# A change to a kernel

A Trainium2 kernel in raw Bass. Each change is traced through the code before it is run; then its result is given, and at the end why.

## The inputs

From the reference program:

~~~python
D_MODEL = 1024
BATCH = 1
SEQ = 512
DEPTH = 2
GRID_W = 64
CTX_LEN = 256
N_MIXERS = 2
RMS_EPS = 1e-6
RW_HEAD = 64
RW_WIDTH = D_MODEL
RW_HEADS = RW_WIDTH // RW_HEAD
W_LORA = 64
A_LORA = 64
RW_IN_COLS = 4 * RW_WIDTH + 2 * (W_LORA + A_LORA)
RW_MIX_COLS = 3 * RW_WIDTH + 2 * (W_LORA + A_LORA)
GN_EPS = 64e-5
DA_HEADS = 8
DA_HEAD = 64
DA_VHEAD = 2 * DA_HEAD
DA_QW = DA_HEADS * 2 * DA_HEAD
DA_VW = DA_HEADS * DA_VHEAD
DA_GW = DA_VW
DA_IN_COLS = 2 * DA_QW + DA_VW + DA_GW
SUBLN_EPS = 1e-5
ROPE_THETA = 10000.0
ROPE_FREQS = DA_HEAD // 4
Q_BLOCK = 128
N_A = (DEPTH + 1) // 2
N_B = DEPTH // 2
HEAD_DIM = 64
N_HEADS_MOBA = 6
N_HEADS_DIL = 6
N_HEADS_MEM = 4
D_MOBA = N_HEADS_MOBA * HEAD_DIM
D_DIL = N_HEADS_DIL * HEAD_DIM
D_MEM = N_HEADS_MEM * HEAD_DIM
D_MIX = D_MOBA + D_DIL + D_MEM
D_IN = 4 * D_MOBA + 4 * D_DIL + 2 * D_MEM
N_MEM = 256
MOBA_BLOCK = 256
MOBA_TOPK = 3
MOBA_Q_CHUNK = 32
DIL_PATTERNS = ((128, 1), (512, 4), (2048, 16))
EPS = 1e-6
def setup_inputs(seed=0):
    out = dict(first_inputs(seed))
    for name, value in second_inputs(seed + 1).items():
        if name != "x":
            out[name + "_2"] = value
    return out
def setup_inputs(seed=0):
    import zlib
    import numpy as np
    out = dict(_drawn_inputs(seed))
    spreads = {}
    factors = {'norm_g': 6.221,
     'rw_w2': 8.0,
     'rw_a0': 7.242,
     'rw_a2': 7.408,
     'rw_gn_g': 45.395,
     'rw_gn_b': 42.481,
     'da_qn': 8.0,
     'da_kn': 8.0,
     'da_lam': 8.0,
     'da_subln': 64.0,
     'mem_2': 2.775,
     'norm_g_2': 8.0,
     'mem_norm_g_2': 25.204,
     'qk_g_2': 8.0}
    for name, (base, spread) in spreads.items():
        noise = np.random.default_rng([zlib.crc32(name.encode()), seed]).standard_normal(out[name].shape)
        drawn = base * np.exp(spread * noise) if base else spread * noise
        out[name] = jnp.asarray(drawn.astype(out[name].dtype))
    for name, factor in factors.items():
        out[name] = (out[name] * factor).astype(out[name].dtype)
    return out
~~~

## The kernel

This version passes the check below. Parts that the changes do not touch are left out, as marked.

~~~python
from contextlib import ExitStack
import math
import numpy as np
import concourse.bass as bass
from concourse import mybir
ALU = mybir.AluOpType
ACT = mybir.ActivationFunctionType
F32 = mybir.dt.float32
F32R = mybir.dt.float32r
AX = mybir.AxisListType
NCTX, NLAT, NT = 256, 512, 768
NEG = -1.0e30
DECAY = math.exp(-0.5)
LAM_INIT = 0.8 - 0.6 * math.exp(-0.3)
NSLOT = 4
PCOLS = {}
_n = 0
for _name, _w in (("cs", 16), ("ada_b", 48), ("norm_g", 16), ("mu", 26), ("kk", 8), ("ka", 8), ("rk", 8),
                  ("gn_g", 8), ("gn_b", 8), ("a0", 16), ("qn", 1), ("kn", 1), ("subln", 1), ("ng2", 16),
                  ("mng2", 16), ("qkg", 12), ("lam", 256)):
    PCOLS[_name] = (_n, _w)
    _n += _w
NPAR = _n
CCOLS = {}
# ... lines 25 to 28 left out
NCON = _n
RCOLS = {"tri": (0, 512), "msk": (512, 512), "lvl": (1024, 2 * 6 * 128)}
NRC = 1024 + 1536
ACOLS = {"rot1": (0, 128), "rot2": (128, 128), "cos1": (256, 768), "sin1": (1024, 768)}
NAC = 1792
BCOLS = {"rot2": (0, 128), "cos2": (128, 512), "sin2": (640, 512), "mw1": (1152, 512), "mw2": (1664, 512)}
NBC = 2176
# ... lines 36 to 89 left out
class Prog:
    def __init__(self, nc, ctx):
        self.nc, self.ctx = nc, ctx
        self.q = {e: [] for e in ("pe", "act", "dve", "pool", "sp")}
        self.sem = {e: ctx.enter_context(nc.semaphore("s_" + e)) for e in self.q}
        self.n = {e: 0 for e in self.q}
        self.seen = {e: {} for e in self.q}
        self.slots = {}
    def wait(self, e, *toks):
        for t in toks:
            if t is None:
                continue
            if isinstance(t, list):
                self.wait(e, *t)
                continue
            s, v = t
            if self.seen[e].get(id(s), 0) < v:
                self.seen[e][id(s)] = v
                self.q[e].append(lambda eng, s=s, v=v: eng.wait_ge(s, v))
    def op(self, e, fn, *toks):
        self.wait(e, *toks)
        self.n[e] += 1
        s = self.sem[e]
        self.q[e].append(lambda eng: fn(eng).then_inc(s, 1))
        return (s, self.n[e])
    def quiet(self, e, fn, *toks):
        self.wait(e, *toks)
        self.q[e].append(fn)
    def dma(self, slot, dst, src, *toks, e="sp"):
        self.wait(e, *toks)
        if slot not in self.slots:
            self.slots[slot] = [self.ctx.enter_context(self.nc.semaphore("d_" + slot)), 0]
        r = self.slots[slot]
        r[1] += 16
        self.q[e].append(lambda eng, s=r[0]: eng.dma_start(dst, src).then_inc(s, 16))
        return (r[0], r[1])
    def last(self, e):
        return (self.sem[e], self.n[e]) if self.n[e] else None
    def play(self, e, eng):
        for f in self.q[e]:
            f(eng)
def build(nc, T):
    with ExitStack() as ctx:
        P = Prog(nc, ctx)
        body(nc, ctx, P, T)
        block = ctx.enter_context(nc.Block())
        @block.sync
        def _(e):
            P.play("sp", e)
        @block.gpsimd
        def _(e):
            P.play("pool", e)
        @block.scalar
        def _(e):
            P.play("act", e)
        @block.vector
        def _(e):
            P.play("dve", e)
        @block.tensor
        def _(e):
            P.play("pe", e)
def body(nc, ctx, P, T):
    def sb(c, name, cols):
        return c.enter_context(nc.sbuf_tensor(name, [128] + list(cols), F32))
    def pe(fn, *t):
        return P.op("pe", fn, *t)
    tables = [""]
    def act(out, in_, f, *t, scale=1.0, bias=0.0, accum=None):
        want = {ACT.Exp: "el", ACT.Ln: "el", ACT.Silu: "silu", ACT.Sigmoid: "sig", ACT.Tanh: "tanh"}.get(f)
        if want and want != tables[0]:
            tables[0] = want
            if want == "el":
                P.quiet("act", lambda e: e.preload_act_table_set("natural_log_exp_and_others"))
        if accum is None:
            return P.op("act", lambda e: e.activation(out, in_, f, bias=bias, scale=scale), *t)
        return P.op("act", lambda e: e.activation(out, in_, f, bias=bias, scale=scale, accum_out=accum), *t)
    def copy(e, out, in_, *t):
        if e == "act":
            return P.op("act", lambda g: g.activation(out, in_, ACT.Copy), *t)
        return P.op(e, lambda g: g.tensor_copy(out, in_), *t)
    def tt(e, out, a, b, o, *t):
        return P.op(e, lambda g: g.tensor_tensor(out, a, b, o), *t)
    def ts(e, out, a, s1, s2, o0, o1, *t):
        if o1 is None:
            return P.op(e, lambda g: g.tensor_scalar(out, a, s1, None, o0), *t)
        return P.op(e, lambda g: g.tensor_scalar(out, a, s1, s2, o0, o1), *t)
    def stt(out, a, s, b, o0, o1, *t):
        return P.op("dve", lambda g: g.scalar_tensor_tensor(out=out, in0=a, scalar=s, in1=b, op0=o0, op1=o1), *t)
    psum = ctx.enter_context(nc.psum_tensor("ps", [128, 8, 512], F32))
    bank_free = Banks()
    bank, bank2 = bank_free.take, bank_free.take2
    def mms(lst, *toks, skip=False):
        P.wait("pe", *toks)
        for k, (o, l, r, st, sp_) in enumerate(lst):
            f = lambda e, o=o, l=l, r=r, st=st, sp_=sp_: e.matmul(o, l, r, start=st, stop=sp_, skip_group_check=skip)
            if k == len(lst) - 1:
                return P.op("pe", f)
            P.quiet("pe", f)
    con = sb(ctx, "con", [NCON])
    par = sb(ctx, "par", [NPAR])
    t_con = P.dma("con", con[:, :], T["con"])
    t_par = P.dma("par", par[:, :], T["par"])
    P.t_in = [t_con, t_par]
    def C(name, a=0, n=None):
        o, w = CCOLS[name]
        return con[:, o + a:o + (w if n is None else a + n)]
    def Q(name, a=0, n=None):
        o, w = PCOLS[name]
        return par[:, o + a:o + (w if n is None else a + n)]
    ident, ones, blk = C("ident"), C("ones"), C("blk")
    EPS = {v: C("eps", k, 1) for k, v in enumerate((1e-6, 1e-5, 64e-5, 1e-12))}
    def transposes(lst, *toks):
        P.wait("pe", *toks)
        for k, (o, i) in enumerate(lst):
            f = lambda e, o=o, i=i: e.transpose(o, i, ident)
            if k == len(lst) - 1:
                return P.op("pe", f)
            P.quiet("pe", f)
    class Ring:
        now = None
        def __init__(self, c, name, n):
            self.buf, self.name, self.n, self.k = sb(c, name, [n, 8, 128]), name, n, 0
            self.free = [[P.last(e) for e in ("pe", "act", "dve", "pool")]] * n
            Ring.now = self
        def load(self, src):
            i = self.k % self.n
            self.k += 1
            return i, P.dma(f"{self.name}{i}", self.buf[:, i, :, :], src, self.free[i])
    sm = sb(ctx, "sm", [160])
    modcs = sb(ctx, "modc", [2, 24, 2])
# ... lines 220 to 222 left out
    def modulation(layer, done):
        modc, AB = modcs[:, layer], ABs[:, layer]
        R = Ring.now
        i = bank()
        P.wait("pe", bank_free[i], t_cs, t_con)
        for m in range(24):
            w, tw = R.load(T["ada"][layer, m])
# ... lines 230 to 235 left out
        bank_free[i] = [t1]
# ... lines 237 to 239 left out
    def rstd(src_sq, widths, R, lhs, eps, n, t_sq, *free, N=None):
        out = []
        for (a, b) in widths:
# ... lines 243 to 247 left out
            M = (src_sq[0] if N is None else N)[:, a:b]
            t3 = ts("dve", M, psum[:, i, 0:b - a], 0.5 / n, 0.5 * eps, ALU.mult, ALU.add, t1)
            bank_free[i] = [t3]
            t4 = tt("pool", M, M, R[:, a:b], ALU.mult, t2, t3)
            t5 = tt("pool", M, M, R[:, a:b], ALU.mult, t4)
            out.append(P.op("dve", lambda e, M=M, r=R[:, a:b]: e.scalar_tensor_tensor(
                out=r, in0=M, scalar=1.5, in1=r, op0=ALU.subtract, op1=ALU.mult, reverse0=True), t5))
        return out
    def spans(W):
        return [(0, 256), (256, 768)] if W == 768 else ([(0, 512)] if W == 512 else [(0, 256)])
    def normed(c, xT, W, hT, A, B, t_x, t_ab, tag, streams, *free):
        R = sb(c, "R" + tag, [W])
# ... lines 260 to 264 left out
        for k in range(8):
            for a, b, s in streams:
                t = stt(hT[:, k, a:b], xT[:, k, a:b], A(k, s), R[:, a:b], ALU.mult, ALU.mult, tr, t_ab, t_pe)
                if B is not None:
                    t = act(hT[:, k, a:b], hT[:, k, a:b], ACT.Identity, t, bias=B(k, s))
            last.append(t)
        return last
    def proj_cm(wsrc, hT, W, t_h, K=8):
        R = Ring.now
        w, tw = R.load(wsrc)
        res = []
        t = None
        for a, b in spans(W):
            i = bank()
            t = mms([(psum[:, i, 0:b - a], R.buf[:, w, k, :], hT[:, k, a:b], k == 0, k == K - 1) for k in range(K)],
                    tw, t_h, bank_free[i])
            res.append((i, a, b))
        R.free[w] = t
        return res, t
    def proj_tm(wsrc, hT, W, t_h, dst, e, *free):
        R = Ring.now
# ... lines 286 to 288 left out
        for n0 in range(0, W // 128, 4):
            n1 = min(W // 128, n0 + 4)
            i = bank()
            P.wait("pe", bank_free[i])
            for n in range(n0, n1):
                t = mms([(psum[:, i, 128 * (n - n0):128 * (n - n0) + 128], hT[:, k, 128 * n:128 * n + 128],
                          R.buf[:, w, k, :], k == 0, k == 7) for k in range(8)], tw, t_h)
            tc = copy(e, dst[:, n0:n1, :], psum[:, i, 0:128 * (n1 - n0)].rearrange("p (n c) -> p n c", c=128), t, *free)
            bank_free[i] = [tc]
            outs.append(tc)
        R.free[w] = t
        return outs
    def barrier():
        toks = [P.last(e) for e in ("pe", "act", "dve", "pool")]
        for e in P.q:
            P.wait(e, *toks)
    kit = Kit()
    kit.sb = sb
    kit.act = act
    kit.copy = copy
    kit.tt = tt
    kit.ts = ts
    kit.stt = stt
    kit.mms = mms
    kit.psum = psum
    kit.bank = bank
    kit.bank2 = bank2
    kit.bank_free = bank_free
# ... lines 317 to 339 left out
class Banks:
    def __init__(self):
        self.free = [[] for _ in range(8)]
        self.order = list(range(8))
    def __getitem__(self, i):
        return self.free[i]
    def __setitem__(self, i, toks):
        self.free[i] = toks
        self.order.append(i)
    def take(self):
        return self.order.pop(0)
    def take2(self):
        for i in self.order:
            j = i ^ 1
            if j in self.order:
                self.order.remove(i)
                self.order.remove(j)
                return min(i, j)
        raise RuntimeError("no two banks side by side")
def pace(*gens):
    left = [[0, n, g] for g, n in gens]
    while left:
        x = min(left, key=lambda x: (x[0] + 1) / x[1])
        x[0] += 1
        try:
            next(x[2])
        except StopIteration:
            left.remove(x)
def weave(*gens):
    gens = list(gens)
    while gens:
        for g in list(gens):
            try:
                next(g)
            except StopIteration:
                gens.remove(g)
class Kit:
    pass
def time_mix(nc, P, T, g_):
    sb, act, copy, tt, ts, stt, mms, psum = g_.sb, g_.act, g_.copy, g_.tt, g_.ts, g_.stt, g_.mms, g_.psum
    bank, bank_free, C, Q = g_.bank, g_.bank_free, g_.C, g_.Q
    ident, blk, modc, AB = g_.ident, g_.blk, g_.modcs[:, 0], g_.ABs[:, 0]
    transposes, rstd, spans, proj_cm, barrier = g_.transposes, g_.rstd, g_.spans, g_.proj_cm, g_.barrier
    t_con, t_par = g_.t_con, g_.t_par
    A = lambda k, s: AB[:, k, s:s + 1]
    B = lambda k, s: modc[:, k, s:s + 1]
# ... lines 386 to 389 left out
    xT = sb(cx, "xT0", [8, NT])
    t_x = P.dma("x", xT[:, :, :], T["x"], e="act")
    mods = {}
    weave(g_.modulation(0, mods))
# ... lines 394 to 398 left out
    w0b = sb(c, "w0b", [2, 1024])
    t_w2 = P.dma("lw2", lw2[:, :, :], T["lw2"])
    t_w0 = P.dma("w0b", w0b[:, :, :], T["w0b"])
    tl = sb(c, "tl", [NT])
    la = sb(c, "la", [NT])
# ... lines 404 to 407 left out
    kb = [sb(c, f"km{i}", [NT]) for i in range(2)]
    gbuf = [sb(c, f"gbuf{i}", [2, NT]) for i in range(2)]
    sqb = [sb(c, f"sqb{i}", [2, NT]) for i in range(1)] * 2
    sgb = [sb(c, f"sgb{i}", [1024]) for i in range(1)] * 2
    t_mu1 = ts("dve", omu[:, 0, :], Q("mu"), -1.0, 1.0, ALU.mult, ALU.add, t_par)
    t_mu2 = ts("dve", omu[:, 1, :], Q("mu"), 0.5, None, ALU.mult, None)
    t_zero = None
    for i in range(2):
        for cc in (0, 257, 770):
            t_zero = P.op("pool", lambda e, i=i, cc=cc: e.memset(pads[i][:, cc:cc + 1], 0.0))
    nmix = [0]
    padfree = [None, None]
    def mix(wsrc, mucol, dst, *free):
# ... lines 421 to 424 left out
        for (b, a, e_) in res:
            o = 1 if a == 0 else 2
            tp = copy("act", pad[:, a + o:e_ + o], psum[:, b, 0:e_ - a], t, t_zero, padfree[i])
            bank_free[b] = [tp]
        t1 = tt("dve", ss[:, 0:769], pad[:, 0:769], pad[:, 2:771], ALU.add, tp)
# ... lines 430 to 439 left out
    t_la = mix(T["rw_in"][33], 25, la)
    stored = []
    sfree = [None, None]
    sgfree = [None, None]
    M_ = {}
    def project(gp):
        u = gp % 2
        f = sfree[u]
        X = M_[gp] = {}
        X["k"] = mix(T["rw_in"][8 + gp], 8 + gp, kb[u], f)
        yield
        X["r"] = mix(T["rw_in"][gp], gp, s7[u][:, 2, :], f)
        yield
        X["v"] = mix(T["rw_in"][16 + gp], 16 + gp, s7[u][:, 4, :], f)
        yield
        res, t = proj_cm(T["rw_in"][24 + gp], hT, NT, t_h)
        for (i, a, b) in res:
            t = act(gbuf[u][:, 0, a:b], psum[:, i, 0:b - a], ACT.Silu, t, f)
            bank_free[i] = [t]
        X["g"] = t
        yield
    def post(gp):
        u = gp % 2
        X = M_[gp]
        S7, k = s7[u], kb[u]
        sq, rr = sqb[u][:, 0, :], sqb[u][:, 1, :]
        col = Q("kk", gp, 1)
        t = ts("dve", S7[:, 3, :], k[:, :], col, None, ALU.mult, None, X["k"], sfree[u])
        tq = act(sq, S7[:, 3, :], ACT.Square, t, P.last("dve"), P.last("pool"))
        yield
        t = rstd([sq], spans(NT), rr, blk, 1e-12, 1.0, tq)
        t_kk = tt("dve", S7[:, 3, :], S7[:, 3, :], rr, ALU.mult, t)
        yield
        tb = {}
        for d in range(2):
            bd, kd = S7[:, 0 if d == 0 else 5, :], S7[:, 1 if d == 0 else 6, :]
            for a, b in spans(NT):
                i = bank()
                t = mms([(psum[:, i, 0:b - a], lw2[:, 2 + d, 128 * gp:128 * gp + 128], la[:, a:b], True, True)],
                        t_w2, t_la, bank_free[i])
                ta = act(bd[:, a:b], psum[:, i, 0:b - a], ACT.Sigmoid, t, sfree[u], bias=Q("a0", 8 * d + gp, 1))
                bank_free[i] = [ta]
            t = ts("dve", kd, bd, -1.0, Q("ka", gp, 1), ALU.add, ALU.mult, ta)
            t_kd = stt(kd, kd, 1.0, k[:, :], ALU.add, ALU.mult, t, X["k"])
            tb[d] = (t_kd, stt(bd, bd, -1.0, S7[:, 3, :], ALU.mult, ALU.mult, ta, t_kk))
        yield
        bon = sq
        t = tt("dve", bon, S7[:, 1, :], S7[:, 6, :], ALU.add, tb[0][0], tb[1][0])
        t = stt(bon, bon, Q("rk", gp, 1), S7[:, 2, :], ALU.mult, ALU.mult, t, X["r"])
        for a, b in spans(NT):
            i = bank()
            t1 = mms([(psum[:, i, 0:b - a], blk, bon[:, a:b], True, True)], t, bank_free[i])
            t1 = tt("dve", gbuf[u][:, 1, a:b], psum[:, i, 0:b - a], S7[:, 4, a:b], ALU.mult, t1, X["v"], sfree[u])
            bank_free[i] = [t1]
        w = [tb[0], tb[1]]
        w = [tb[0][1], tb[1][1], t1, X["g"], X["v"], X["r"]]
        td = []
        for n in range(6):
            td.append(P.dma(f"st{n}", T["str"][gp, n], S7[:, :, 128 * n:128 * n + 128], *w))
        td.append(P.dma("sbg", T["bg"][gp], gbuf[u][:, :, :], *w))
        sfree[u] = td + [t1, tb[0][1], tb[1][1]]
        stored.extend(td)
        yield
    nsg = [0]
    def decays():
        for d in range(2):
            for n in range(6):
                u = nsg[0] % 2
                nsg[0] += 1
                for z in range(2):
                    i = bank()
                    t = mms([(psum[:, i, :], tl[:, 128 * n:128 * n + 128], lw2[:, d, 512 * z:512 * z + 512],
                              True, True)], t_w2, t_tl, bank_free[i])
                    t = tt("dve", sgb[u][:, 512 * z:512 * z + 512], psum[:, i, :], w0b[:, d, 512 * z:512 * z + 512],
                           ALU.add, t, t_w0, sgfree[0])
                    bank_free[i] = [t]
                t = act(sgb[u][:, :], sgb[u][:, :], ACT.Sigmoid, t)
                t = P.dma("sgst", T["sg"][d, n], sgb[u][:, :], t)
                sgfree[0] = t
                stored.append(t)
                yield
    weave(project(0))
    dg = decays()
    mg = g_.modulation(1, mods)
    for gp in range(8):
        fill = [(dg, 12), (mg, 25)] if gp == 0 else []
        if gp < 7:
            pace((post(gp), 4), (project(gp + 1), 4), *fill)
        else:
            weave(post(gp))
    P.t_mod = mods[1]
    barrier()
    c.close()
    c = ExitStack()
    rc = sb(c, "rc", [NRC])
    t_rc = P.dma("rc", rc[:, :], T["rc"])
    TRI = lambda d: rc[:, 256 * d:256 * d + 256]
    MSK = lambda d: rc[:, 512 + 256 * d:512 + 256 * d + 256]
    LVL = lambda d, l: rc[:, 1024 + (6 * d + l) * 128:1024 + (6 * d + l + 1) * 128]
    NL = 3
    ld = sb(c, "ld", [NL, 2, 2, 5, 128])
    sgl = sb(c, "sgl", [NL, 2, 256])
    oTs = sb(c, "oT", [2, 2, NT])
    trs_ = sb(c, "tr", [2, 2, 1792])
    inv = c.enter_context(nc.sbuf_tensor("inv", [128, 2, 2048], F32R))
    idr = c.enter_context(nc.sbuf_tensor("idr", [128, 128], F32R))
    t_idr = copy("dve", idr[:, :], ident, t_con)
    S = sb(c, "S", [2, 2, 2, 128])
    keep = sb(c, "keep", [3, 2, 2560])
    pcs = sb(c, "pcs", [3, 2, 4])
    K2 = {}
    for z in range(3):
        for d in range(2):
            o = 0
            for nm, w in (("rho", 256), ("Lb", 512), ("Lk", 512), ("kt", 256), ("bt", 256), ("vt", 256),
                          ("W1", 256), ("W2", 256)):
                K2[z, nm, d] = keep[:, z, d, o:o + w]
                o += w
    Ut2 = sb(c, "Ut", [2, 2, 256])
    F_ = [0, 1, 2, 3, 4, 5]
    B_ = [1, 0, 5, 4, 3, 2]
    hl = [(j, p) for j in range(2) for p in range(2)]
    X2 = {}
    hs = lambda ap, h: ap[:, 128 * h:128 * h + 128]
    b2 = lambda ap: ap.rearrange("p (q t) -> p q t", q=2)
    v4 = lambda ap: ap.rearrange("p (h t) -> p h t", h=4)
# ... lines 566 to 571 left out
    def fetch(u):
        g, m = divmod(u, 6)
        tile = (F_[m], B_[m])
        w = u % NL
        X = X2[u] = {}
        for d in range(2):
            a = 0 if d == 0 else 2
            src = T["str"][2 * g:2 * g + 2, tile[d], :, a:a + 5, :].rearrange("q p n t -> p q n t")
            f = readers.get(u - NL)
            t1 = P.dma(f"ld{w}{d}", ld[:, w, d].rearrange("p q n t -> p q (n t)"),
                       src.rearrange("p q n t -> p q (n t)"), stored, f)
            t2 = P.dma(f"sl{w}{d}", sgl[:, w, d, :], T["sg"][d, tile[d], :, 256 * g:256 * g + 256], f)
            X[d] = {"t_ld": t1, "t_sg": t2}
    t_osp = []
    def prepare(u):
# ... lines 587 to 590 left out
        w = u % NL
        pw = [P.last("pe"), P.last("dve"), P.last("act"), P.last("pool")]
        for d in range(2):
            X = x[d]
            X["tok"] = slice(128 * tile[d], 128 * tile[d] + 128)
            tr = trs_[:, u % 2]
            L5 = lambda nm, d=d: ld[:, w, d, :, {"b": 0, "kd": 1, "r": 2, "kk": 3, "v": 4}[nm] if d == 0 else
                                    {"r": 0, "kk": 1, "v": 2, "b": 3, "kd": 4}[nm], :]
            t_ld, t_sg = X["t_ld"], X["t_sg"]
            K_ = {nm: K2[z, nm, d] for nm in ("rho", "Lb", "Lk", "kt", "bt", "vt", "W1", "W2")}
            Pinv = at = tr[:, d, 0:256]
            AR = tr[:, d, 256:768].rearrange("p (q s t) -> p q s t", q=2, s=2)
            be, ka = tr[:, d, 768:1024], tr[:, d, 1024:1280]
            LKs = tr[:, d, 768:1280]
            LA = tr[:, d, 1280:1792]
            i = bank()
            t = mms([(psum[:, i, 256 * p:256 * p + 256], sgl[:, w, d, 128 * p:128 * p + 128], TRI(d),
                      True, True) for p in range(2)], t_sg, t_rc, bank_free[i])
            cum = psum[:, i, :].rearrange("p (q s t) -> p q s t", q=2, s=2)
            t1 = act(AR[:, :, 1, :], cum[:, :, 0, :], ACT.Exp, t, *pw)
            t2 = act(b2(Pinv), cum[:, :, 0, :], ACT.Exp, scale=-1.0)
            t3 = act(AR[:, :, 0, :], cum[:, :, 1, :], ACT.Exp)
            bank_free[i] = [t3]
            e0 = 63 if d == 0 else 0
            tpc = copy("pool", pcs[:, z, d, :].rearrange("p (q c) -> p q c", q=2), AR[:, :, 1, e0:128:64], t1, *pw)
            ta2 = tt("dve", AR[:, :, 0, :], AR[:, :, 0, :], L5("kk"), ALU.mult, t3, t_ld)
            ta1 = tt("dve", AR[:, :, 1, :], AR[:, :, 1, :], L5("r"), ALU.mult, t1, tpc, t_ld)
            tb = tt("pool", b2(be), b2(Pinv), L5("b"), ALU.mult, t2, t_ld, *pw)
            tk_ = tt("dve", b2(ka), b2(Pinv), L5("kd"), ALU.mult, t2, t_ld)
            X["tro"] = copy("pool", b2(K_["rho"]), AR[:, :, 1, :], ta1)
            i = bank()
            t = transposes([(psum[:, i, 128 * p:128 * p + 128], b2(be)[:, p, :]) for p in range(2)] +
                           [(psum[:, i, 256 + 128 * p:384 + 128 * p], b2(ka)[:, p, :]) for p in range(2)],
                           tb, tk_, bank_free[i])
            t4 = copy("act", K_["bt"], psum[:, i, 0:256], t)
            t5 = copy("act", K_["kt"], psum[:, i, 256:512])
            bank_free[i] = [t5]
            i = bank()
            t = transposes([(psum[:, i, 128 * p:128 * p + 128], AR[:, p, 0, :]) for p in range(2)] +
                           [(psum[:, i, 256 + 128 * p:384 + 128 * p], L5("v")[:, p, :]) for p in range(2)],
                           ta2, t_ld, bank_free[i])
            readers.setdefault(u, []).extend([t, ta1, ta2, tb, tk_])
            t6 = copy("act", at, psum[:, i, 0:256], t, tk_, tb)
            t7 = copy("act", K_["vt"], psum[:, i, 256:512])
            bank_free[i] = [t7]
            X.update(t7=t7, t6=t6)
            yield
            msk = MSK(d).rearrange("p (s t) -> p s t", s=2)
            got = []
            for which, src in ((0, be), (1, ka)):
                for j in range(2):
                    i = bank()
                    t = mms([(psum[:, i, 256 * p:256 * p + 256], b2(src)[64 * j:64 * j + 64, p, :],
                              AR[64 * j:64 * j + 64, p, :, :], True, True) for p in range(2)],
                            ta1, ta2, bank_free[i])
                    got.append((which, j, i, t))
            for which, j, i, t in got:
                pv = psum[:, i, :].rearrange("p (q s t) -> p q s t", q=2, s=2)
# ... lines 649 to 652 left out
                t = tt("dve", strict, pv[:, :, 0, :], msk[:, 0, :].unsqueeze(1).to_broadcast([128, 2, 128]),
                       ALU.mult, t)
                t_L = tt("dve", incl, pv[:, :, 1, :], msk[:, 1, :].unsqueeze(1).to_broadcast([128, 2, 128]),
                         ALU.mult)
                bank_free[i] = [t_L]
                if which == 0:
                    t_LA = t_L
            yield
            i = bank()
            t = mms([(psum[:, i, 64 * (2 * p + j):64 * (2 * p + j) + 64], hs(LKs, 2 * j + p),
                      K_["vt"][:, 64 * (2 * p + j):64 * (2 * p + j) + 64], True, True) for j, p in hl],
                    t_L, t7, bank_free[i])
            X["t_y0"] = copy("act", K_["W2"], psum[:, i, 0:256], t)
            bank_free[i] = [X["t_y0"]]
            X.update(LA=LA, at=at, K=K_, tpc=tpc, t_LA=t_LA)
            yield
    def invert(u):
        x = X2[u]
        pw = [P.last("pe"), P.last("dve"), P.last("act"), P.last("pool")]
        for d in range(2):
            X = x[d]
            D, E, Y, NTb = (inv[:, d, 512 * w:512 * w + 512] for w in range(4))
            LA, t_LA = X["LA"], X["t_LA"]
            lv = lambda l, d=d: LVL(d, l).unsqueeze(1).to_broadcast([128, 4, 128])
            idb = ident.unsqueeze(1).to_broadcast([128, 4, 128])
            t = tt("dve", v4(E), v4(LA), lv(0), ALU.mult, t_LA, *pw)
            X["t_e"] = tt("dve", v4(E), v4(E).bitcast(F32), idb, ALU.add, t)
            i = bank()
            t = mms([(psum[:, i, 128 * h:128 * h + 128], hs(E, h), idr[:, :], True, True) for h in range(4)],
                    X["t_e"], t_idr, bank_free[i])
            X["t_d"] = copy("act", D, psum[:, i, :], t)
            bank_free[i] = [X["t_d"]]
            X["t_n"] = tt("pool", v4(NTb), v4(LA), lv(1), ALU.mult, t_LA, *pw)
            X.update(D=D, E=E, Y=Y, NTb=NTb, lv=lv)
        yield
        for l in range(1, 6):
            for d in range(2):
                X = x[d]
                i = bank()
                t = mms([(psum[:, i, 128 * h:128 * h + 128], hs(X["NTb"], h), hs(X["D"], h), True, True)
                         for h in range(4)], X["t_n"], X["t_d"], bank_free[i])
                X["ty"] = copy("act", X["Y"], psum[:, i, :], t)
                bank_free[i] = [X["ty"]]
                if l < 5:
                    X["t_n"] = tt("pool", v4(X["NTb"]), v4(X["LA"]), X["lv"](l + 1), ALU.mult, t)
            yield
            for d in range(2):
                X = x[d]
                i = bank()
                td = mms([(psum[:, i, 128 * h:128 * h + 128], hs(X["E"], h), hs(X["Y"], h), True, True)
                          for h in range(4)], X["ty"], X["t_e"], bank_free[i])
                if l < 5:
                    i2 = bank()
                    te = mms([(psum[:, i2, 128 * h:128 * h + 128], hs(X["Y"], h), hs(X["E"], h), True, True)
                              for h in range(4)], bank_free[i2])
                X["t_d"] = tt("dve", X["D"], X["D"].bitcast(F32), psum[:, i, :], ALU.add, td)
                bank_free[i] = [X["t_d"]]
                if l < 5:
                    X["t_e"] = tt("dve", X["E"], X["E"].bitcast(F32), psum[:, i2, :], ALU.add, te)
                    bank_free[i2] = [X["t_e"]]
            yield
        for d in range(2):
            X = x[d]
            i = bank()
            t = mms([(psum[:, i, 128 * h:128 * h + 128], hs(X["D"], h), idr[:, :], True, True)
                     for h in range(4)], X["t_d"], bank_free[i])
            X["t_e"] = copy("act", X["E"], psum[:, i, :], t)
            bank_free[i] = [X["t_e"]]
            i = bank()
            t = mms([(psum[:, i, 128 * h:128 * h + 128], hs(X["LA"], h), hs(X["D"], h).bitcast(F32), True, True)
                     for h in range(4)], bank_free[i])
            idb = ident.unsqueeze(1).to_broadcast([128, 4, 128])
            t1 = tt("pool", v4(X["D"]), idb, v4(X["D"]).bitcast(F32), ALU.subtract, t)
            X["ty"] = tt("dve", X["Y"], X["D"].bitcast(F32), psum[:, i, :], ALU.add, t1)
            bank_free[i] = [X["ty"]]
        yield
        for d in range(2):
            X = x[d]
            i = bank()
            t = mms([(psum[:, i, 128 * h:128 * h + 128], hs(X["Y"], h), hs(X["E"], h), True, True)
                     for h in range(4)], X["ty"], X["t_e"], bank_free[i])
            X["t_e"] = tt("dve", X["LA"], X["E"].bitcast(F32), psum[:, i, :], ALU.add, t)
            bank_free[i] = [X["t_e"]]
        yield
        for d in range(2):
            X = x[d]
            W1, W2 = X["K"]["W1"], X["K"]["W2"]
            i = bank()
            t = mms([(psum[:, i, 64 * (2 * p + j):64 * (2 * p + j) + 64], hs(X["LA"], 2 * j + p),
                      W2[:, 64 * (2 * p + j):64 * (2 * p + j) + 64], True, True) for j, p in hl],
                    X["t_e"], X["t_y0"], bank_free[i])
            X["t_w2"] = copy("act", W2, psum[:, i, 0:256], t)
            bank_free[i] = [X["t_w2"]]
            i = bank()
            t = mms([(psum[64 * j:64 * j + 64, i, 128 * p:128 * p + 128],
                      X["at"][:, 64 * (2 * p + j):64 * (2 * p + j) + 64], hs(X["LA"], 2 * j + p), True, True)
                     for j, p in hl], X["t6"], bank_free[i])
            X["t_w1"] = copy("act", W1, psum[:, i, 0:256], t)
            bank_free[i] = [X["t_w1"]]
    def chain(u):
# ... lines 753 to 760 left out
        K_ = {(nm, d): K2[z, nm, d] for nm in ("rho", "Lb", "Lk", "kt", "bt", "vt", "W1", "W2") for d in range(2)}
        Ut = Ut2[:, u % 2]
        for s in range(2):
            half = (s, 1 - s)
            iu = bank()
            P.wait("pe", bank_free[iu])
            for d in range(2):
                r0 = 64 * half[d]
                w1 = b2(K_["W1", d])
                t_u = mms([(psum[r0:r0 + 64, iu, 128 * p:128 * p + 128], w1[:, p, r0:r0 + 64],
                            S[:, d, s_cur[d], p, :], True, True) for p in range(2)], x[d]["t_w1"], t_s[d])
            for d in range(2):
                r0 = 64 * half[d]
# ... lines 774 to 776 left out
            for d in range(2):
                r0 = 64 * half[d]
                if s == 0:
                    x[d]["io"] = bank()
                    P.wait("pe", bank_free[x[d]["io"]])
                io = x[d]["io"]
                x[d]["t_os"] = mms([(psum[:, io, 256 * s + 64 * p:256 * s + 64 * p + 64], S[:, d, s_cur[d], p, :],
                                     b2(K_["rho", d])[:, p, r0:r0 + 64], True, True) for p in range(2)],
                                   x[d]["tro"])
            yield
            for d in range(2):
# ... lines 788 to 792 left out
                for p in range(2):
                    o_ = psum[:, i, 128 * p:128 * p + 128]
                    cs = slice(128 * p, 128 * p + 128)
                    lst += [(o_, K_["kt", d][r0:r0 + 64, cs], K_["vt", d][r0:r0 + 64, cs], True, False),
                            (o_, K_["bt", d][r0:r0 + 64, cs], Ut[r0:r0 + 64, d, cs], False, True)]
                ts_ = mms(lst, x[d]["t_u"], bank_free[i])
                pc = b2(pcs[:, z, d, :])[:, :, half[d]:half[d] + 1]
# ... lines 800 to 810 left out
        for d in range(2):
            X = x[d]
            i = bank()
            lst = []
            for j, p in hl:
                o_ = psum[64 * j:64 * j + 64, i, 128 * p:128 * p + 128]
                cs = slice(64 * (2 * p + j), 64 * (2 * p + j) + 64)
                lst += [(o_, K_["vt", d][:, cs], hs(K_["Lk", d], 2 * j + p), True, False),
                        (o_, Ut[:, d, cs], hs(K_["Lb", d], 2 * j + p), False, True)]
            t = mms(lst, X["t_u"], bank_free[i])
            first = (tile[d], d) in ((0, 0), (1, 1), (2, 0), (3, 0), (4, 1), (5, 1))
            od = oT[:, :, X["tok"]]
            src = psum[:, i, 0:256].rearrange("p (q t) -> p q t", q=2)
            if first:
                t1 = copy("act", od, src, t, ofree[g % 2])
            else:
                t1 = tt("dve", od, od, src, ALU.add, t, t_o[g])
            bank_free[i] = [t1]
            io = X["io"]
            for s in range(2):
                hf = s if d == 0 else 1 - s
                o2 = oT[:, :, 128 * tile[d] + 64 * hf:128 * tile[d] + 64 * hf + 64]
                t1 = tt("dve", o2, o2, psum[:, io, 256 * s:256 * s + 128].rearrange("p (q t) -> p q t", q=2),
                        ALU.add, t1, X["t_os"])
            bank_free[io] = [t1]
            t_o[g].append(t1)
            yield
        if m == 5:
            ofree[g % 2] = P.dma(f"os{g % 2}", T["o"][:, 2 * g:2 * g + 2, :], oT, t_o[g])
            t_osp.append(ofree[g % 2])
    fetch(0)
    fetch(1)
    weave(prepare(0))
    fetch(2)
    pace((invert(0), 14), (prepare(1), 6))
    for u in range(24):
        if u + 3 < 24:
            fetch(u + 3)
        parts = [(chain(u), 7)]
        if u + 1 < 24:
            parts.append((invert(u + 1), 14))
        if u + 2 < 24:
            parts.append((prepare(u + 2), 6))
        pace(*parts)
    barrier()
    for e in P.q:
        P.wait(e, t_osp)
    c.close()
    c = ExitStack()
    g_.Ring(c, "wo", 6)
    yT = sb(c, "yT", [8, NT])
    xT = sb(c, "xTb", [8, NT])
    t_xl = P.dma("xl", xT[:, :, :], T["x"], e="act")
    ol = [sb(c, f"ol{i}", [NT]) for i in range(4)]
    bgl = [sb(c, f"bgl{i}", [2, NT]) for i in range(4)]
    sq4 = [sb(c, f"sq4{i}", [2, NT]) for i in range(2)]
    t_y = []
    lfree = [None] * 4
    def readout(gp):
        u = gp % 4
        o, bg = yT[:, gp, :], bgl[u]
        to = P.dma(f"ol{u}", ol[u][:, :], T["o"][:, gp, :], lfree[u], e="act")
        tb = P.dma(f"bgl{u}", bg[:, :, :], T["bg"][gp], lfree[u], e="act")
        yield
        sq, rr = sq4[gp % 2][:, 0, :], sq4[gp % 2][:, 1, :]
        for a, b in spans(NT):
            i = bank()
            t = mms([(psum[:, i, 0:b - a], blk, ol[u][:, a:b], True, True)], to, bank_free[i])
            t = stt(o[:, a:b], psum[:, i, 0:b - a], -1.0 / 64, ol[u][:, a:b], ALU.mult, ALU.add, t)
            bank_free[i] = [t]
        yield
        tq = act(sq, o, ACT.Square, t, P.last("pool"), P.last("dve"))
        yield
        tr_ = rstd([sq], spans(NT), rr, blk, 64e-5, 64.0, tq)
        yield
        t = tt("dve", o, o, rr, ALU.mult, tr_)
        t = ts("dve", o, o, Q("gn_g", gp, 1), Q("gn_b", gp, 1), ALU.mult, ALU.add, t)
        t = tt("dve", o, o, bg[:, 1, :], ALU.add, tb, t)
        t = tt("dve", o, o, bg[:, 0, :], ALU.mult, t)
        lfree[u] = [t, P.last("pe")]
        t_y.append(t)
    weave(readout(0), readout(1))
    weave(readout(2), readout(3))
    weave(readout(4), readout(5))
    weave(readout(6), readout(7))
    for k in range(8):
        res, t = proj_cm(T["rw_out"][k], yT, NT, t_y)
        for (i, a, b) in res:
# ... lines 899 to 901 left out
            bank_free[i] = [tx]
    P.t_x1 = P.dma("xs", T["x1"], xT[:, :, :], tx)
    barrier()
    for e in P.q:
        P.wait(e, P.t_x1)
    c.close()
class Scratch:
    def __init__(self, sb, c, W, tag, n):
        self.sets = [(sb(c, f"sq{tag}{i}", [W]), sb(c, f"R{tag}{i}", [W]), sb(c, f"tm{tag}{i}", [512])) for i in range(n)]
        self.free = [None] * n
        self.k = 0
    def take(self):
        i = self.k % len(self.sets)
        self.k += 1
        return i
def norm_rope(g_, buf, W, gcol, sc, t, table=None, a0=0):
# ... lines 918 to 931 left out
    n = W - a0
    tm = g_.mms([(g_.psum[:, i, 0:n], rot, buf[:, a0:W], True, True)], t, t_tab, g_.bank_free[i])
    t1 = g_.tt("dve", tmp[:, 0:n], g_.psum[:, i, 0:n], sin, ALU.mult, tm)
    g_.bank_free[i] = [t1]
    t2 = g_.tt("pool", buf[:, a0:W], buf[:, a0:W], cos, ALU.mult, tm)
    t3 = g_.tt("dve", buf[:, a0:W], buf[:, a0:W], tmp[:, 0:n], ALU.add, t1, t2)
    sc.free[u] = [t, t3]
    yield t3
def diff_layer(nc, P, T, g_):
    sb, act, copy, tt, ts, stt, mms, psum = g_.sb, g_.act, g_.copy, g_.tt, g_.ts, g_.stt, g_.mms, g_.psum
    bank, bank2, bank_free, C, Q = g_.bank, g_.bank2, g_.bank_free, g_.C, g_.Q
    modc, AB = g_.modcs[:, 1], g_.ABs[:, 1]
# ... lines 944 to 948 left out
    ac = sb(c, "ac", [NAC])
    t_ac = P.dma("ac", ac[:, :], T["ac"])
    g_.Ring(c, "wd", 5)
    t_ab = P.t_mod
    cx = ExitStack()
    xT = sb(cx, "xT1", [8, NT])
    t_x = P.dma("x1l", xT[:, :, :], T["x1"], P.t_x1)
    A = lambda k, s: AB[:, k, s:s + 1]
    B = lambda k, s: modc[:, k, s:s + 1]
# ... lines 958 to 973 left out
    def two(name, cols):
        return [sb(c, f"{name}{i}", cols) for i in range(2)]
    qb, kb, vb, gb = two("qb", [512]), two("kb", [NT]), two("vb", [6, 128]), two("gb", [512])
    sc = Scratch(sb, c, NT, "a", 3)
    NP_ = 3
    p0 = [sb(c, f"p0{i}", [NT]) for i in range(NP_)]
    p1 = [sb(c, f"p1{i}", [NT]) for i in range(NP_)]
    aT = two("aT", [6, 512])
    st = [sb(c, f"st{i}", [8]) for i in range(NP_)]
    cos, sin = ac[:, 512:1024], ac[:, 1280:1792]
    table = (ac[:, 0:128], cos, sin, t_ac)
# ... lines 985 to 990 left out
    def project(h):
# ... lines 992 to 994 left out
        res, t = proj_cm(T["da_in"][h], hl, 512, t_h)
        tq = copy("act", q[:, :], psum[:, res[0][0], :], t, f)
        bank_free[res[0][0]] = [tq]
        yield
        res, t = proj_cm(T["da_in"][8 + h], hT, NT, t_h)
        for (i, a0, a1) in res:
            tk = copy("act", k[:, a0:a1], psum[:, i, 0:a1 - a0], t, f)
            bank_free[i] = [tk]
        yield
# ... lines 1004 to 1017 left out
        bank_free[res[0][0]] = [tg]
# ... lines 1019 to 1026 left out
    def attend(h):
# ... lines 1028 to 1031 left out
        S = {}
        def scores(qt):
            u = npair[0] % NP_
            npair[0] += 1
            s_ = st[u]
            pr = (p0[u], p1[u])
            te = []
            for cc in range(2):
                i = bank2()
                t = mms([(psum[:, i + (a0 // 512), 0:a1 - a0], q[64 * cc:64 * cc + 64, 128 * qt:128 * qt + 128],
                          k[64 * cc:64 * cc + 64, a0:a1], True, True) for a0, a1 in ((0, 512), (512, 768))],
                        tq, tk, bank_free[i], bank_free[i + 1])
                sp_ = psum[:, i:i + 2, :].rearrange("p a n -> p (a n)")[:, 0:768]
# ... lines 1045 to 1049 left out
                bank_free[i + 1] = [t]
                te.append(t)
            S[qt] = (u, te)
        def combine(qt):
            u, te = S[qt]
            s_ = st[u]
            pr = (p0[u], p1[u])
            t = P.op("dve", lambda e, s_=s_: e.reciprocal(s_[:, 4:6], s_[:, 2:4]), te)
# ... lines 1058 to 1060 left out
            for n0, n1 in ((0, 4), (4, 6)):
                i = bank()
                t = transposes([(psum[:, i, 128 * (n - n0):128 * (n - n0) + 128], pr[0][:, 128 * n:128 * n + 128])
                                for n in range(n0, n1)], ta, bank_free[i])
                t2 = copy("dve" if n0 else "act", aT[b][:, n0:n1, 128 * qt:128 * qt + 128],
                          psum[:, i, 0:128 * (n1 - n0)].rearrange("p (n c) -> p n c", c=128), t, fin[b])
                bank_free[i] = [t2]
                t_at.append(t2)
            pfree[u] = [t, ta]
        scores(0)
# ... lines 1071 to 1081 left out
        bank_free[i] = [t]
# ... lines 1083 to 1104 left out
        bank_free[i] = [tx]
    P.x2, P.t_x2 = x2, tx
    barrier()
    c.close()
def second_block(nc, P, T, g_):
    sb, act, copy, tt, ts, stt, mms, psum = g_.sb, g_.act, g_.copy, g_.tt, g_.ts, g_.stt, g_.mms, g_.psum
    bank, bank2, bank_free, C, Q = g_.bank, g_.bank2, g_.bank_free, g_.C, g_.Q
# ... lines 1112 to 1122 left out
    def two(name, cols):
        return [sb(c, f"{name}{i}", cols) for i in range(2)]
    qb, kb, vb, gb = two("qc", [512]), two("kc", [512]), two("vc", [4, 128]), two("gc", [512])
    sc = Scratch(sb, c, 512, "c", 3)
    NP_ = 4
    pr = [sb(c, f"pc{i}", [512]) for i in range(NP_)]
    aT = [sb(c, f"aTc{i}", [4, 512]) for i in range(3)]
    st = [sb(c, f"stc{i}", [8]) for i in range(NP_)]
# ... lines 1131 to 1152 left out
        bank_free[res[0][0]] = [tq]
# ... lines 1154 to 1156 left out
        bank_free[res[0][0]] = [tk]
# ... lines 1158 to 1168 left out
        bank_free[res[0][0]] = [tg]
# ... lines 1170 to 1175 left out
    def attend(pi):
# ... lines 1177 to 1180 left out
        io = bank()
        P.wait("pe", bank_free[io])
        t_at = {0: [], 1: []}
        a_ = {}
        S = {}
# ... lines 1186 to 1224 left out
        tpv = []
        def values(j):
            nkt = 4 if kind < 2 else 2
            lst = []
            for z in range(nkt):
                q0 = 128 * z if kind < 2 else 0
                lst.append((psum[64 * j:64 * j + 64, io, q0:512], v[:, z, 64 * j:64 * j + 64],
                            aT[a_[j]][:, z, q0:512], z == 0, z == nkt - 1))
            t = mms(lst, t_at[j], tv, skip=True)
            afree[a_[j]] = [t]
            tpv.append(t)
# ... lines 1236 to 1248 left out
        bank_free[io] = [t]
        fin[b] = [tpv[-1], t]
        t_y.append(t)
    for l in range(2):
        cl = ExitStack()
        A = lambda k, s: Q("ng2", 8 * l + k, 1)
# ... lines 1255 to 1272 left out
        cl.close()
        P.wait("act", P.last("pe"), P.last("dve"))
        P.wait("dve", P.last("pe"), P.last("act"))
    t = P.dma("out", T["out"], x2[:, :, :], t_x)
    P.wait("sp", t)
def kernel(**inputs):
    import numpy as _np
# ... lines 1280 to 1282 left out
    I = {k: _np.asarray(v) for k, v in inputs.items()}
    def cm(a):
        return a.T.reshape(8, 128, -1).transpose(1, 0, 2)
    def wb(w):
        n = w.shape[-1] // 128
        lead = w.shape[:-2]
        k = len(lead)
        a = w.reshape(*lead, 8, 128, n, 128)
        return _np.ascontiguousarray(a.transpose(*range(k), k + 2, k + 1, k, k + 3))
    def cols(v):
        return v.reshape(-1, 128).T
    con, rc, ac, bc = constants()
    par = _np.zeros((128, NPAR), _np.float32)
    def put(name, a):
        o, w = PCOLS[name]
        par[:, o:o + w] = a.reshape(128, w)
# ... lines 1299 to 1308 left out
    two = lambda v: _np.tile(v, 2)[:, None]
# ... lines 1310 to 1333 left out
    T, feed = {}, {}
    for k, a in arrays.items():
        a = _np.ascontiguousarray(a)
        feed["in_" + k] = a
        T[k] = nc.dram_tensor("in_" + k, a.shape, _mybir.dt.float32, kind="ExternalInput").ap()
    for k, shape in (("str", (8, 6, 128, 7, 128)), ("bg", (8, 128, 2, 768)), ("sg", (2, 6, 128, 1024)),
                     ("o", (128, 8, 768))):
        T[k] = nc.dram_tensor("s_" + k + "_dram", shape, _mybir.dt.float32, kind="Internal").ap()
    T["x1"] = nc.dram_tensor("x1s", (128, 8, 768), _mybir.dt.float32, kind="Internal").ap()
    T["out"] = nc.dram_tensor("out_x", (128, 8, 512), _mybir.dt.float32, kind="ExternalOutput").ap()
# ... lines 1344 to 1348 left out
~~~

## The check

Each version is built for the chip and then run in the instruction-level simulator with its race detector on. The run must end, and the outputs must be finite and agree with the reference within bounds. A version can fail by a data race, a semaphore race, a deadlock, NaN or inf, wrong values, a read of memory that it has not written, or a refusal by the build. The simulator fills memory that was never written with NaN and refuses most reads of bytes that still belong to an earlier tile.

## Change 1, to the kernel above

~~~diff
--- before.py
+++ after.py
@@ -495,8 +495,8 @@
         w = [tb[0][1], tb[1][1], t1, X["g"], X["v"], X["r"]]
         td = []
         for n in range(6):
-            td.append(P.dma(f"st{n}", T["str"][gp, n], S7[:, :, 128 * n:128 * n + 128], *w))
-        td.append(P.dma("sbg", T["bg"][gp], gbuf[u][:, :, :], *w))
+            td.append(P.dma(f"st{n}", T["str"][gp, n], S7[:, :, 128 * n:128 * n + 128], *w, e="pool"))
+        td.append(P.dma("sbg", T["bg"][gp], gbuf[u][:, :, :], *w, e="pool"))
         sfree[u] = td + [t1, tb[0][1], tb[1][1]]
         stored.extend(td)
         yield
@@ -514,7 +514,7 @@
                            ALU.add, t, t_w0, sgfree[0])
                     bank_free[i] = [t]
                 t = act(sgb[u][:, :], sgb[u][:, :], ACT.Sigmoid, t)
-                t = P.dma("sgst", T["sg"][d, n], sgb[u][:, :], t)
+                t = P.dma("sgst", T["sg"][d, n], sgb[u][:, :], t, e="pool")
                 sgfree[0] = t
                 stored.append(t)
                 yield
@@ -529,6 +529,8 @@
             weave(post(gp))
     P.t_mod = mods[1]
     barrier()
+    for e in P.q:
+        P.wait(e, stored)
     c.close()
     c = ExitStack()
     rc = sb(c, "rc", [NRC])
@@ -618,6 +620,7 @@
             tb = tt("pool", b2(be), b2(Pinv), L5("b"), ALU.mult, t2, t_ld, *pw)
             tk_ = tt("dve", b2(ka), b2(Pinv), L5("kd"), ALU.mult, t2, t_ld)
             X["tro"] = copy("pool", b2(K_["rho"]), AR[:, :, 1, :], ta1)
+            yield
             i = bank()
             t = transposes([(psum[:, i, 128 * p:128 * p + 128], b2(be)[:, p, :]) for p in range(2)] +
                            [(psum[:, i, 256 + 128 * p:384 + 128 * p], b2(ka)[:, p, :]) for p in range(2)],
@@ -677,13 +680,16 @@
             idb = ident.unsqueeze(1).to_broadcast([128, 4, 128])
             t = tt("dve", v4(E), v4(LA), lv(0), ALU.mult, t_LA, *pw)
             X["t_e"] = tt("dve", v4(E), v4(E).bitcast(F32), idb, ALU.add, t)
-            i = bank()
-            t = mms([(psum[:, i, 128 * h:128 * h + 128], hs(E, h), idr[:, :], True, True) for h in range(4)],
-                    X["t_e"], t_idr, bank_free[i])
-            X["t_d"] = copy("act", D, psum[:, i, :], t)
-            bank_free[i] = [X["t_d"]]
             X["t_n"] = tt("pool", v4(NTb), v4(LA), lv(1), ALU.mult, t_LA, *pw)
             X.update(D=D, E=E, Y=Y, NTb=NTb, lv=lv)
+        yield
+        for d in range(2):
+            X = x[d]
+            i = bank()
+            t = mms([(psum[:, i, 128 * h:128 * h + 128], hs(X["E"], h), idr[:, :], True, True) for h in range(4)],
+                    X["t_e"], t_idr, bank_free[i])
+            X["t_d"] = copy("act", X["D"], psum[:, i, :], t)
+            bank_free[i] = [X["t_d"]]
         yield
         for l in range(1, 6):
             for d in range(2):
@@ -842,15 +848,15 @@
     fetch(1)
     weave(prepare(0))
     fetch(2)
-    pace((invert(0), 14), (prepare(1), 6))
+    pace((invert(0), 15), (prepare(1), 8))
     for u in range(24):
         if u + 3 < 24:
             fetch(u + 3)
         parts = [(chain(u), 7)]
         if u + 1 < 24:
-            parts.append((invert(u + 1), 14))
+            parts.append((invert(u + 1), 15))
         if u + 2 < 24:
-            parts.append((prepare(u + 2), 6))
+            parts.append((prepare(u + 2), 8))
         pace(*parts)
     barrier()
     for e in P.q:
~~~

### Trace

1. The diff in order.
   - (a) `post`: the six `st{n}` stores and the `sbg` store go from the sp queue to the pool queue. They touch S7, gbuf, and DRAM `str` and `bg`.
   - (b) `decays`: the `sgst` store goes to pool. It touches sgb and DRAM `sg`.
   - (c) After `barrier()`, every queue waits on all of `stored`, before `c.close()`.
   - (d) `prepare`: one more `yield` per direction, after the `rho` copy and before the first transposes.
   - (e) `invert`: the transpose of E into D moves to a second loop after a new `yield`.
   - (f) Pace counts: 14 to 15 and 6 to 8.

2. (a), legality. The Trainium skill's DMA page allows plain copies from GpSimd through SWDGE. Both sides are float32 and SBUF to DRAM, so there is no cast, and 128 partitions lead. One `st` store has 128 × 7 = 896 runs of 512 bytes. At 16 bytes per descriptor that is about 14 KiB per side. Six in a row make about 84 KiB a side, against a ring of 16 partitions × 16 KiB = 256 KiB. That leaves room.

3. (a), are the sources written? `w` holds `tb[0][1], tb[1][1], t1, X["g"], X["v"], X["r"]`. Planes 0, 1, 5 and 6 and the final plane 3 come from vector instructions at or before those tokens on the same FIFO queue, and planes 2 and 4 come with r and v. `P.dma` calls `self.wait(e, *toks)` with e="pool", so the waits now sit on the pool queue ahead of each store. gbuf half 0 is covered by `X["g"]` and half 1 by `t1`.

4. (a), can S7[u] be overwritten early? `sfree[u] = td + [...]` still carries the DMA tokens, and `project(gp+2)` passes `f` to its writers. The token is a (semaphore, value) pair, so the waiting engine does not care which queue issued the store.

5. (a), can the semaphore `d_st0` be met by mixed increments? It grows 16, 32, …, 128 over gp 0 to 7. For gp=1, `pace((post(1), 4), (project(2), 4))` runs post step 1, then project step 1, whose `mix` receives f = td(0). The mix lines that place `*free` are partly left out. The stores of post(1) are emitted in its fourth step and need t1, a vector instruction that depends on the sigmoids of step 3. Whether f lands on the vector or the scalar queue, that queue has passed the wait for 16 before t1 can exist. So store 1 follows the wait on store 0.
   For gp=7 there is no `project(8)`, so st0 of gp 6 and of gp 7 may be in flight together, and a wait for 112 can be emitted while the last 16 are also coming.

6. Does that last case matter? `P.wait` goes through `stored` in order, so any queue that waits for 112 then waits for 128, and 128 needs every increment of both stores. No memory is touched between the two waits in hunk (c). The kernel above already had this: sp waits over `stored` inside `fetch(0)` with both stores issued on one queue. Both still share one queue and one semaphore. What is new is that the other engines wait too. A small doubt remains about how strictly the detector views the intermediate value.

7. (b) `decays` reuses one sgb buffer, since `* 2` repeats one element. Trip 0: the add waits on `sgfree[0]` = None, the sigmoid follows, and the store on pool raises d_sgst to 16. Trip 1: the vector add waits `sgfree[0]` = 16 before writing, and the next store depends on that add through the sigmoid. Trip 11 reaches 192. Only one is in flight at a time, so no mixed increment is possible.

8. Could pool blocking on stores deadlock? Every token is made when its producer is emitted, and each wait names an earlier producer. So emission order satisfies every queue, whatever pool waits for. Pool multiplications in `rstd` may sit behind a store's wait, but that wait needs only instructions emitted earlier. Vector work in 2-port modes can delay SWDGE descriptors, which costs time only.

9. (c) Are all stores in `stored` by then? `pace` runs each generator until StopIteration, so `decays` ends in gp=0 and `weave(post(7))` appends the last seven. The waits precede `c.close()`, so the `rc` load and later writes cannot touch S7, gbuf or sgb while stores read them. `fetch` still passes `stored` for its str load; sp has already seen those values, and the sg load comes after on the same queue. DRAM write before read is closed across queues by the full semaphore counts.

10. (d) What is open at the new yield? The cumulative-sum bank was released by `bank_free[i] = [t3]`, and the next `bank()` comes after, so no bank is held. `be`, `ka`, `AR`, `at`, `K_`, `ta2`, `tb` and `tk_` are generator locals, and `L5` binds d by default.
    The tr buffer is `u % 2`. At iteration u=0, prepare(2) writes tr[0] while invert(1) uses tr[1]; invert(0) was exhausted in the earlier `pace`. At u=10, prepare(12) and invert(11) also differ. The last prepare is 23, at u=21.
    keep uses three slots, its z line being left out. With z as u modulo 3, prepare(12), invert(11) and chain(10) take 0, 2 and 1. `pw`, taken in prepare's first step, covers the previous user.

11. (d), `readers.setdefault(u, [])` is now filled one step later. At iteration u `fetch(u+3)` asks for `readers.get(u)`, and prepare(u) was exhausted by iteration u-2, or by the lead-in for u=0 and 1. Both directions' entries are there.

12. (e) First loop: E is formed, and NTb on pool, both with `*pw`. `X.update(D=D, E=E, Y=Y, NTb=NTb, lv=lv)` precedes the yield, so the second loop's `X["E"]` and `X["D"]` exist and are per direction. The matmul waits `X["t_e"], t_idr, bank_free[i]`, and the scalar copy waits on it. The prior readers of D are ordered through the E write's `*pw`. Level 1 waits `X["t_n"], X["t_d"]`, both set. The first E update waits `te`, which is behind the transpose on the FIFO tensor queue. F32R operands are unchanged.

13. (f) `invert` yields 2 + 10 + 2 = 14 times plus a final step: 15. `prepare` yields 4 × 2 = 8. The counts only steer interleaving. Could banks run out? invert holds none at a yield and prepare releases its four within a step. chain's io banks are held across yields, as its printed lines show, but no new holder is added.

14. Weighing. The riskiest new access is the phase-2 reuse of S7 and gbuf memory under pool-issued stores; `P.wait(e, stored)` before `c.close()` closes it. The shared semaphore of the gp 6 and gp 7 stores leaves slight doubt, as do the hidden lines of chain and mix. The forecast is that the version passes.

Verdict before the run: it passes the check (chance of passing: 86 in 100).

### Result

The version failed with a semaphore race.

~~~text
SemaphoreRace: DVE (I-6772) waits for semaphore $121 d_st0 >= 112, which can be met by Pool (I-994) (incremented it to 112) and also by Pool (I-1014) (incremented it to 128): on hardware the wait may pass after either.
~~~

## Trying a fix

Steps 5 and 6 already found this: the stores of gp 6 and gp 7, Pool I-994 (to 112) and I-1014 (to 128), are unordered on `d_st0`. The DVE wait for 112 is the loop over `stored` from hunk (c); waiting for 128 next does not excuse it. Each queue must meet 128 first.

~~~diff
--- before.py
+++ after.py
@@ -531,5 +531,5 @@
     barrier()
     for e in P.q:
-        P.wait(e, stored)
+        P.wait(e, stored[::-1])
     c.close()
     c = ExitStack()
~~~

Reversed, the list asks 128 of each `st` semaphore and of `sbg`, and 192 of `sgst`, first; `seen` then drops the smaller values, also in `fetch`. A full count has no later increment to mix with, and it still covers every store before `c.close()`. Earlier `sfree` waits such as 96 stay, with store 6 likely ordered after store 5 by the vector writes in `mix`. The hidden lines and the untested phase-2 reordering carry the remaining risk. Chance of passing: 86 in 100.

The patched version passed the check.

The run confirms that the wait on a full count clears the message; the patched version was not run on a chip. The patch removes the ambiguous wait and gives up nothing of the change. Each queue waited for the full counts before it touched memory in the failing version too, so on a chip both versions protect the memory alike, and the patch only quiets the check. "Each queue must meet 128 first" is too strong: one semaphore per buffer parity for the `st` and `sbg` stores would likely do too. The forecast's remark on `mix` guesses at left-out lines. No run tested the hunks in `prepare` and `invert` alone.

## Why change 1 failed

The message reports a case of this rule: a wait for at least a count races with an uncounted increment that can meet it in place of a counted one and is ordered neither after the wait nor after the increments it counted. The store of gp 7 is issued without a wait for the completion of the store of gp 6, and before the DVE wait for 112, so its increment is ordered after neither. Before the change, sp issued both stores and then took the waits over `stored` in `fetch`. That version passed, but sharing a queue does not order the completions of two DMAs across the engines, and no run shows why the check accepted it. On a chip the early pass is harmless here: the same queue waits for the full count before it touches memory.

The trace in hindsight. Step 6 went wrong. Step 5 had the exact pair, "a wait for 112 can be emitted while the last 16 are also coming", and step 6 dismissed it because the queue "then waits for 128". That argument shows that memory is safe; the check fails a semaphore race as such, whatever wait follows.

Step 6 also leaned on "The kernel above already had this". There sp issued the stores, and hunk (a) put them on the pool queue, so the precedent did not carry over. Step 6 noticed only that "the other engines wait too" and left it as a small doubt, and step 14 kept it slight.

The check lists "a semaphore race" as a failure of its own, beside a data race. That was reason enough before the run not to dismiss the pair, although the detector's wording is shown only in the message. The patched version takes out the intermediate wait that step 6 had excused. Step 2 counted six stores and omitted `sbg`, without effect on the result.

To carry over. When a change makes other queues wait on a list of DMA tokens, check for each semaphore whether a listed value below the last can be reached while a later DMA on it is in flight and ordered neither behind the earlier one nor behind the wait. A following wait for the full count makes the memory safe but does not remove the semaphore race that this check reports; waiting for the full count first does.
